# A change to a kernel

A Trainium2 kernel in Tile. Each change is traced through the code before it is run; then its result is given, and at the end why.

## The inputs

From the reference program:

~~~python
D_MODEL = 1024
BATCH = 1
SEQ = 512
DEPTH = 1
N_MEM = 256
NSA_WIDTH = D_MODEL // 2
HG_WIDTH = D_MODEL - NSA_WIDTH
NSA_HEAD_DIM = 64
NSA_HEADS = NSA_WIDTH // NSA_HEAD_DIM
NSA_KV_GROUPS = 2
NSA_HPG = NSA_HEADS // NSA_KV_GROUPS
CMP_BLOCK = 32
CMP_STRIDE = 16
CMP_HIDDEN = 256
SEL_BLOCK = 64
SEL_TOP_N = 16
WINDOW = 512
Q_BLOCK = 128
FORCE_BONUS = 1.0e4
HG_KEY_DIM = 128
HG_VAL_DIM = 128
HG_HEADS = HG_WIDTH // HG_VAL_DIM
HG_CHUNK = 64
XA_HEADS = 4
XA_HEAD_DIM = D_MODEL // XA_HEADS
MOE_GROUPS = 4
MOE_EXPERTS_PER_GROUP = 8
MOE_N_EXPERTS = MOE_GROUPS * MOE_EXPERTS_PER_GROUP
MOE_TOP_K = 2
MOE_D_FF = 512
MOE_BLOCK = 128
DEEPNORM_ALPHA = (2.0 * DEPTH) ** 0.25
DEEPNORM_BETA = (8.0 * DEPTH) ** -0.25
LN_EPS = 1e-5
RMS_EPS = 1e-6
NEG_INF = -1e30
NSA_Q_COLS = NSA_HEADS * NSA_HEAD_DIM
NSA_KV_COLS = NSA_KV_GROUPS * NSA_HEAD_DIM
NSA_GATE_COLS = NSA_HEADS * 3
HG_QF_COLS = HG_HEADS * HG_KEY_DIM
HG_IV_COLS = HG_HEADS * HG_VAL_DIM
~~~

The reference program's inputs, by name, type and shape:

~~~text
x: float32 [1, 512, 1024]
mem: float32 [1, 256, 1024]
w_in: float32 [1, 1024, 3352]
cmp_pe_k: float32 [1, 32, 64]
cmp_pe_v: float32 [1, 32, 64]
cmp_w1_k: float32 [1, 2048, 256]
cmp_w2_k: float32 [1, 256, 64]
cmp_w1_v: float32 [1, 2048, 256]
cmp_w2_v: float32 [1, 256, 64]
nsa_norm_g: float32 [1, 512]
hg_lb_logits: float32 [2, 512]
hg_norm_g: float32 [1, 128]
w_out: float32 [1, 1024, 1024]
ln1_g: float32 [1, 1024]
ln1_b: float32 [1, 1024]
xa_wq: float32 [1, 1024, 1024]
xa_wk: float32 [1, 1024, 1024]
xa_wv: float32 [1, 1024, 1024]
xa_wo: float32 [1, 1024, 1024]
ln2_g: float32 [1, 1024]
ln2_b: float32 [1, 1024]
moe_w_group: float32 [1, 1024, 4]
moe_b_group: float32 [1, 4]
moe_w_expert: float32 [1, 1024, 32]
moe_b_expert: float32 [1, 32]
moe_w_gate: float32 [1, 32, 1024, 512]
moe_w_up: float32 [1, 32, 1024, 512]
moe_w_down: float32 [1, 32, 512, 1024]
ln3_g: float32 [1, 1024]
ln3_b: float32 [1, 1024]
~~~

## The kernel

This version passes the check below. Parts that the changes do not touch are left out, as marked.

~~~python
from contextlib import ExitStack
from itertools import zip_longest
import numpy as np
import concourse.bacc as bacc
import concourse.bass as bass
import concourse.tile as tile
from concourse import mybir
from concourse.bass_utils import run_bass_kernel_spmd
F32 = mybir.dt.float32
F32R = mybir.dt.float32r
BF16 = mybir.dt.bfloat16
I32 = mybir.dt.int32
U8 = mybir.dt.uint8
AF = mybir.ActivationFunctionType
OP = mybir.AluOpType
AX = mybir.AxisListType
P = 128
S = 512
D = 1024
NT = S // P
KD = D // P
NEG = -1e30
ALPHA = 2.0 ** 0.25
LN_EPS = 1e-5
RMS_EPS = 1e-6
NE = 32
SLOTS = 2 * S
# ... lines 28 to 30 left out
NOWHERE = 65536.0
FITS = "a block starts below the number of token-expert pairs, 1024"
def body(ctx, tc, A, out):
    nc = tc.nc
    V, SC, PO, PE, SP = nc.vector, nc.scalar, nc.gpsimd, nc.tensor, nc.sync
    const = ctx.enter_context(tc.tile_pool(name="const", bufs=1))
    lnp = ctx.enter_context(tc.tile_pool(name="lnp", bufs=4))
    psum = ctx.enter_context(tc.tile_pool(name="psum", bufs=1, space=bass.MemoryType.PSUM))
    cA = ctx.enter_context(ExitStack())
    cna = cA.enter_context(tc.tile_pool(name="cna", bufs=1))
    soft = cA.enter_context(tc.tile_pool(name="soft", bufs=2))
    strm = cA.enter_context(tc.tile_pool(name="strm", bufs=3))
    one = cA.enter_context(tc.tile_pool(name="one", bufs=1))
# ... lines 44 to 46 left out
    def slot(tag, name, shape, dt=F32):
# ... lines 48 to 51 left out
    def bank(name, tag=None):
        if tag is None:
            tag = ("ps", "pj", "ps", "ph", "ps", "pj", "ps", "ph")[turn[0] % 8]
            turn[0] += 1
        return psum.tile([P, 512], F32, name=name, tag=tag, bufs=BANKS[tag])
    def f(ap):
        return ap.bitcast(F32)
    def mm(o, l, r, start, stop):
        PE.matmul(o, l, r, start=start, stop=stop, skip_group_check=True)
# ... lines 61 to 64 left out
    def parts(hi, lo, src, scale=None):
# ... lines 66 to 76 left out
    PO.iota(jmp, pattern=[[1, P]], base=0, channel_multiplier=-1, allow_small_or_imprecise_dtypes=True)
    ident = const.tile([P, P], F32, name="ident")
    V.tensor_scalar(ident, jmp, 0.0, None, op0=OP.is_equal)
    identb = cna.tile([P, P], BF16, name="identb")
    V.tensor_scalar(identb, jmp, 0.0, None, op0=OP.is_equal)
    maskb = cna.tile([P, P], BF16, name="maskb")
    V.tensor_scalar(maskb, jmp, 0.0, NEG, op0=OP.is_gt, op1=OP.mult)
    before = const.tile([P, P], BF16, name="before")
    V.tensor_scalar(before, jmp, 0.0, None, op0=OP.is_gt)
    ones = cna.tile([P, P], F32, name="ones")
    PO.memset(ones, 1.0)
    epsr = const.tile([P, 2], F32, name="epsr")
# ... lines 89 to 132 left out
        for _ in proj_parts(ws, rhs, outs):
# ... lines 134 to 143 left out
    def halves_of_banks(name, n, tag=None):
        bs = [bank(name, tag) for _ in range(n // 2)]
# ... lines 146 to 184 left out
    ps = bank("pssm")
# ... lines 186 to 222 left out
    w1 = []
    for jq, tg in enumerate(("r0", "r1", "r2", "x1")):
        w1.append(slot(tg, f"w1{jq}", [2, 4, 256]))
        for s, nm in enumerate(("k", "v")):
# ... lines 227 to 231 left out
    bs, os_ = halves_of_banks("psv", NT)
# ... lines 233 to 239 left out
    ps = bank("psg2")
# ... lines 241 to 244 left out
    SC.activation(G, G, AF.Exp, scale=-1.0)
    V.tensor_scalar(G, G, 1.0, None, op0=OP.add)
# ... lines 247 to 259 left out
    w2 = []
    for s, nm in enumerate(("k", "v")):
# ... lines 262 to 274 left out
    V.tensor_scalar(hu, hu, 0.044715, 1.0, op0=OP.mult, op1=OP.add)
    V.tensor_tensor(hu, hu, hid, OP.mult)
    V.tensor_scalar(hu, hu, -20.0, None, op0=OP.max)
    SC.activation(hu, hu, AF.Exp, scale=-2.0 * float(np.sqrt(2.0 / np.pi)))
    V.tensor_scalar(hu, hu, 1.0, None, op0=OP.add)
    V.reciprocal(hu, hu)
    V.tensor_tensor(hid, hid, hu, OP.mult)
    ps = bank("pshT", "ph")
    for c in range(2):
        PE.transpose(ps[:, c * P:(c + 1) * P], hid[:, c * P:(c + 1) * P], ident)
    hT = spare[:, 256:512].rearrange("p (c t) -> p c t", t=P)
# ... lines 286 to 289 left out
    ps = bank("pskc", "ph")
# ... lines 291 to 294 left out
    for hh in range(8):
# ... lines 296 to 301 left out
        ps = bank("psvc", "ph")
# ... lines 303 to 308 left out
    PO.iota(cval, pattern=[[P, NT], [-16, 32]], base=-31, channel_multiplier=1, allow_small_or_imprecise_dtypes=True)
    V.tensor_scalar(cval, cval, 0.0, None, op0=OP.is_ge)
# ... lines 311 to 315 left out
        ps = bank("psct", "ph")
# ... lines 317 to 320 left out
    for i in range(NT):
        ps = bank("psc2", "ph")
# ... lines 323 to 325 left out
        st = soft.tile([P, 3, 8], F32, name="sct")
# ... lines 327 to 337 left out
        ps = bank("psc3", "ph")
# ... lines 339 to 344 left out
    def nsa_pair(hp, fill=None):
# ... lines 346 to 348 left out
        for b in range(2):
            for r in range(2):
                h = 2 * hp + r
                Pt = soft.tile([P, 1280], F32, name="Pt")
                st = soft.tile([P, 3, 4], F32, name="st")
                for i in range(NT):
# ... lines 355 to 362 left out
                    SC.activation(Pt[:, offp[i]:offp[i] + n], ps[:, 0:n], AF.Exp, bias=st[:, 0, i:i + 1],
                                  accum_out=st[:, 1, i:i + 1])
# ... lines 365 to 368 left out
                for i in range(NT):
                    n = (i + 1) * P
                    V.tensor_scalar(Pt[:, offp[i]:offp[i] + n], Pt[:, offp[i]:offp[i] + n], st[:, 2, i:i + 1], None,
                                    op0=OP.mult)
                PT = soft.tile([P, 1280], F32, name="PT", bufs=3)
                for js in ((0,), (1, 3), (2,)):
                    ps = bank("pspt", "ps")
                    c = 0
                    for j in js:
                        for i in range(j, NT):
                            t = PE.transpose(ps[:, c:c + P], Pt[:, offp[i] + j * P:offp[i] + (j + 1) * P], ident)
                            if fill and i == 0:
                                tc.keep_in_program_order(t)
                            c += P
                    o0 = offt[js[0]]
                    (V.tensor_copy if js[0] == 1 else SC.copy)(PT[:, o0:o0 + c], ps[:, 0:c])
                PTs[r] = PT
                yield
            for j in range(NT):
                for r in range(2):
                    n = (NT - j) * P
                    mm(oT[r * 64:(r + 1) * 64, j * P:S], VN[:, j, b * P + g * 64:b * P + g * 64 + 64],
                       PTs[r][:, offt[j]:offt[j] + n], b == 0 and j == 0, False)
        mm(oT, VC[:, g, hp % 2, :], PcT[:, g, :], False, True)
        SC.copy(ON[:, hp, :], oT)
    Q0 = slot("x0", "Q0", [4, S])
    F_ = slot("r0", "F", [4, S])
    K_ = slot("r1", "K", [4, S])
    def hgrn_f():
        for c in range(2):
            pf = [bank("psf", "pj") for _ in range(2)]
            proj_T(ws, x_rhs, pf)
            hs = slice(2 * c, 2 * c + 2)
            for n in range(2):
                V.tensor_scalar(K_[:, 2 * c + n, :], pf[n], -43.0, None, op0=OP.max)
            SC.activation(K_[:, hs], K_[:, hs], AF.Exp, scale=-1.0)
            SC.activation(K_[:, hs], K_[:, hs], AF.Ln, bias=1.0)
            SC.activation(K_[:, hs], K_[:, hs], AF.Exp, scale=-1.0)
            for n in range(2):
# ... lines 408 to 410 left out
                V.tensor_scalar(K_[:, h], K_[:, h], lb[:, 1, h:h + 1], -1.0, op0=OP.subtract, op1=OP.mult)
    def hgrn_q():
        for c in range(2):
            pf = [bank("psq", "pj") for _ in range(2)]
            proj_T(ws, x_rhs, pf)
            for n in range(2):
                SC.copy(Q0[:, 2 * c + n], pf[n])
    HI = slot("r4", "HI", [NT, 512])
    def hgrn_i():
        for c in range(2):
            bs, os_ = halves_of_banks("psi", NT, "pj")
            proj_N(ws, x_lhs, os_)
            for n in range(2):
                SC.copy(HI[:, 2 * n:2 * n + 2, c * 256:(c + 1) * 256], bs[n].rearrange("p (i c) -> p i c", c=256))
    KL = K_
    OH = Q0
    def hgrn_head(h):
        ATT = cna.tile([P, 1280], F32, name="ATT", bufs=2)
        AD = ATT[:, 0:S].rearrange("p (a t) -> p a t", t=P)
        PO.memset(AD, 0.0)
        def level_out(n, lhs, rhs):
            ps = bank("psl", "ph")
            for a in range(4):
                ts = slice(a * P, (a + 1) * P)
                mm(ps[:, ts], lhs[:, ts], rhs[:, ts], a == 0, a == 3)
            V.copy_predicated(AD, lm[:, n, :].unsqueeze(1).to_broadcast([P, 4, P]),
# ... lines 437 to 440 left out
        for n in range(7):
# ... lines 442 to 447 left out
            V.tensor_tensor(q2[:, :, m:2 * m], q2[:, :, m:2 * m], c2[:, :, 0:1].to_broadcast([P, nb, m]), OP.mult)
            PO.tensor_tensor(k2[:, :, 0:m], k2[:, :, 0:m], c2[:, :, 1:2].to_broadcast([P, nb, m]), OP.mult)
# ... lines 450 to 452 left out
            yield
        QK = soft.tile([P, 3, P], F32, name="QK", tag="Pt")
        Qx, Kx = QK[:, 0:2], QK[:, 2]
        SC.copy(Qx[:, 0, :], qu[:, 2 * P:3 * P])
# ... lines 457 to 459 left out
        ps = bank("psx", "ph")
        mm(ps[:, 0:P], kl[:, 0:P], qu[:, P:2 * P], True, False)
        mm(ps[:, P:3 * P], Kx, qx, False, False)
        mm(ps[:, 3 * P:4 * P], kl[:, 2 * P:3 * P], qu[:, 3 * P:4 * P], False, True)
        ps2 = bank("psx2", "ph")
        mm(ps2[:, 0:2 * P], kl[:, P:2 * P], qx, True, True)
        SC.copy(ATT[:, 4 * P:8 * P], ps)
        SC.copy(ATT[:, 8 * P:10 * P], ps2[:, 0:2 * P])
        po = bank("pso", "ph")
        for j in range(NT):
            hi = HI[:, j, h * P:(h + 1) * P]
            mm(po[:, j * P:(j + 1) * P], hi, AD[:, j, :], j == 0, False)
            if j < 3:
                c = (4 * P, 8 * P, 7 * P)[j]
                mm(po[:, (j + 1) * P:S], hi, ATT[:, c:c + (3 - j) * P], False, j == 2)
        SC.copy(OH[:, h, :], po)
    QU = slot("r2", "QU", [4, S])
    def nsa(hp):
        for _ in nsa_pair(hp):
            pass
    def hgrn(*heads):
        for _ in zip_longest(*[hgrn_head(h) for h in heads]):
            pass
# ... lines 483 to 490 left out
    HG = slot("q0", "HG", [4, S])
    SG = slot("t3", "SG", [4, S])
    def gates():
        for c in range(2):
            pf = [bank("psgt", "pj") for _ in range(2)]
            yield from proj_parts(ws, x_rhs, pf)
# ... lines 497 to 499 left out
    for _ in range(EARLY):
        next(fill)
    hgrn(2, 3)
    def rms(rr, pr, n):
        SC.activation(rr, pr, AF.Ln, scale=1.0 / n, bias=epsr[:, 0:1])
        SC.activation(rr, rr, AF.Exp, scale=-0.5)
    SQ = slot("r1", "SQ", [4, S])
    RR = slot("r4", "RR", [4, S])
    for h in range(4):
        PO.tensor_tensor(SQ[:, h], OH[:, h], OH[:, h], OP.mult)
        pr = bank("psr2", "ph")
        mm(pr, ones, SQ[:, h], True, True)
        rms(RR[:, h], pr, 128)
        V.scalar_tensor_tensor(OH[:, h, :], OH[:, h, :], hgg, RR[:, h], op0=OP.mult, op1=OP.mult)
    HH, HL, NH = (slot(f"t{r}", f"mix{r}", [4, S], F32R) for r in range(3))
    NL = slot("q1", "NL", [4, S], F32R)
    def wcols(nm):
        return [[A[nm][0][:, c * 256:(c + 1) * 256]] for c in range(4)]
    def gated():
        for h in range(0, 4, 2):
            hs = slice(h, h + 2)
            V.tensor_scalar(SG[:, hs], HG[:, hs], -43.0, None, op0=OP.max)
            SC.activation(SG[:, hs], SG[:, hs], AF.Exp, scale=-1.0)
            SC.activation(SG[:, hs], SG[:, hs], AF.Ln, bias=1.0)
            SC.activation(SG[:, hs], SG[:, hs], AF.Exp, scale=-1.0)
            V.tensor_tensor(SG[:, hs], SG[:, hs], HG[:, hs], OP.mult)
            V.tensor_tensor(OH[:, hs], OH[:, hs], SG[:, hs], OP.mult)
            SC.copy(HH[:, hs], OH[:, hs])
            V.tensor_tensor(HL[:, hs], OH[:, hs], f(HH[:, hs]), OP.subtract)
    wo_ = stream(wcols("w_out"), halves=[(0, 1), (1, 1), (0, 0), (1, 0), (2, 1), (2, 0), (3, 1), (3, 0)])
    om = {}
    def out_half(c, hi, lo, first, ends=None):
        w = next(wo_)
        if first:
            om[c] = halves_of_banks("psm", NT, ("pj", "ph", None, None)[c])[1]
        for i, o in enumerate(om[c]):
            ts = slice(i * P, (i + 1) * P)
            for k in range(4):
                mm3(o, hi[:, k, ts], lo[:, k, ts], w[:, 0, k, :], w[:, 1, k, :], first and k == 0 and i % 2 == 0,
                    not first and k == 3)
            if ends:
                ends(i)
            yield
    def fills():
        n = 0
        for _ in fill:
            n += 1
            yield
        gated()
        for _ in ws:
            pass
        for c in range(2):
            yield from out_half(c, HH, HL, True)
    fl = fills()
    def steps():
        for n in FILLS:
            for _ in range(n):
                next(fl)
            yield
    for _ in nsa_pair(3, steps()):
        pass
    for _ in fl:
        pass
    pr = bank("psr", "ps")
    for c in range(4):
        sq = soft.tile([P, S], F32, name="sq", tag="PT", bufs=3)
        if c < 3:
            PO.tensor_tensor(sq, ON[:, c], ON[:, c], OP.mult)
        else:
            SC.activation(sq, ON[:, c], AF.Square)
        mm(pr, ones, sq, c == 0, c == 3)
    rr = soft.tile([P, S], F32, name="rr", tag="PT", bufs=3)
    rms(rr, pr, 512)
    for c in range(4):
        V.scalar_tensor_tensor(ON[:, c, :], ON[:, c, :], nsag[:, c:c + 1], rr, op0=OP.mult, op1=OP.mult)
        SC.copy(NH[:, c], ON[:, c])
        V.tensor_tensor(NL[:, c], ON[:, c], f(NH[:, c]), OP.subtract)
    def bcast_rows(t, names):
        for n, nm in enumerate(names):
            SP.dma_start(t[:, n, :], A[nm].to_broadcast([P, D]))
        return t
    stats = {}
    def statistics(xs, i, c, key, n):
        if (key, i) not in stats:
            stats[key, i] = lnp.tile([P, 4, 6], F32, name="bst")[:, 0:n, :]
        V.bn_stats(stats[key, i][:, c, :], xs)
    def residual(xs, ps, i, c, key):
        V.scalar_tensor_tensor(xs, xs, ALPHA, ps, op0=OP.mult, op1=OP.add)
        statistics(xs, i, c, key, 4)
    def moments(i, key):
        ag = lnp.tile([P, 4], F32, name="bag")
        mean, rs = ag[:, 0:1], ag[:, 2:3]
        V.bn_aggr(ag[:, 0:2], stats[key, i].rearrange("p a b -> p (a b)"))
        V.tensor_scalar(mean, mean, -1.0, None, op0=OP.mult)
        SC.activation(rs, ag[:, 1:2], AF.Ln, bias=epsr[:, 1:2])
        SC.activation(rs, rs, AF.Exp, scale=-0.5)
        return mean, rs, ag[:, 3:4]
    def normalise(xt, mean, rs, shift, gb, spare=False):
        if spare:
            V.tensor_tensor(shift, mean, rs, OP.mult)
            SC.activation(xt, xt, AF.Identity, scale=rs, bias=shift)
            PO.tensor_tensor(xt, xt, gb[:, 0, :], OP.mult)
            PO.tensor_tensor(xt, xt, gb[:, 1, :], OP.add)
        else:
            V.scalar_tensor_tensor(xt, xt, mean, gb[:, 0, :], op0=OP.add, op1=OP.mult)
            V.scalar_tensor_tensor(xt, xt, rs, gb[:, 1, :], op0=OP.mult, op1=OP.add)
    x1 = [slot(f"x{a}", f"x1{a}", [2, D]) for a in range(2)]
    for i in range(NT):
        SP.dma_start(x1[i // 2][:, i % 2, :], A["x"][0, i * P:(i + 1) * P, :])
    gb1 = bcast_rows(slot("r2", "gb1", [2, D]), ("ln1_g", "ln1_b"))
    def tok(x, i):
        return x[i // 2][:, i % 2, :]
    for c, half in ((0, 0), (1, 0), (2, 1), (2, 0), (3, 1), (3, 0)):
        cs = slice(c * 256, (c + 1) * 256)
        for _ in out_half(c, *((HH, HL, True) if half else (NH, NL, False)),
                          None if half else lambda i: residual(tok(x1, i)[:, cs], om[c][i], i, c, 1)):
            pass
    for _ in wo_:
        pass
    for i in range(NT):
        normalise(tok(x1, i), *moments(i, 1), gb1)
    mn = slot("r3", "mn", [2, D])
    for m in range(2):
        SP.dma_start(mn[:, m, :], A["mem"][0, m * P:(m + 1) * P, :])
    mT = [slot(f"r{4 + r}", f"mT{r}", [KD, 256], F32R) for r in range(2)]
    for m in range(2):
        for a in range(2):
            ps = bank("psmt")
            for k in range(4):
                PE.transpose(ps[:, k * P:(k + 1) * P], mn[:, m, (4 * a + k) * P:(4 * a + k + 1) * P], ident)
            ks, ts = slice(4 * a, 4 * a + 4), slice(m * P, (m + 1) * P)
            parts(mT[0][:, ks, ts], mT[1][:, ks, ts], ps.rearrange("p (k t) -> p k t", t=P))
    XV = [slot(f"r{r}", f"XV{r}", [2, D], F32R) for r in range(2)]
    ws = stream(wcols("xa_wv") + wcols("xa_wk") + wcols("xa_wq"))
    for c in range(4):
        bs, os_ = halves_of_banks("psxv", 2)
        proj_N(ws, lambda r, n, m: mT[r][:, n, m * P:(m + 1) * P], os_)
        cs = slice(c * 256, (c + 1) * 256)
        parts(XV[0][:, :, cs], XV[1][:, :, cs], bs[0].rearrange("p (m c) -> p m c", c=256))
    x1T = [[slot(f"t{2 * r + a}", f"x1T{r}{a}", [4, S], F32R) for a in range(2)] for r in range(2)]
    for i in range(NT):
        for a in range(2):
            ps = bank("pst")
            for k in range(4):
                PE.transpose(ps[:, k * P:(k + 1) * P], tok(x1, i)[:, (4 * a + k) * P:(4 * a + k + 1) * P], ident)
            ts = slice(i * P, (i + 1) * P)
            parts(x1T[0][a][:, :, ts], x1T[1][a][:, :, ts], ps.rearrange("p (k t) -> p k t", t=P))
    XK = [slot(f"k{r}", f"XK{r}", [KD, 256], F32R) for r in range(2)]
    for c in range(4):
        ps = [bank("psxk") for _ in range(2)]
# ... lines 650 to 653 left out
    for h in range(4):
        XQ = slot(f"q{h % 2}", "XQ", [2, 2, S], F32R)
        pq = [bank("psxq", "pj") for _ in range(2)]
# ... lines 657 to 660 left out
        st = soft.tile([P, 3, 4], F32, name="st")
        for i in range(NT):
            ps = bank("psxs", "ps")
            for kk in range(2):
                n = 2 * h + kk
                ts = slice(i * P, (i + 1) * P)
                mm3(ps[:, 0:256], XQ[:, 0, kk, ts], XQ[:, 1, kk, ts], XK[0][:, n, :], XK[1][:, n, :], kk == 0, kk == 1)
            V.tensor_reduce(st[:, 0, i:i + 1], ps[:, 0:256], AX.X, OP.max, negate=True)
            SC.activation(Px[:, i, :], ps[:, 0:256], AF.Exp, bias=st[:, 0, i:i + 1], accum_out=st[:, 1, i:i + 1])
        V.reciprocal(st[:, 2, :], st[:, 1, :])
        V.tensor_tensor(Px, Px, st[:, 2, :].unsqueeze(2).to_broadcast([P, NT, 256]), OP.mult)
        PXT = [soft.tile([P, 1280], F32R, name=f"PXT{r}", tag="PT", bufs=3)[:, 0:1024].rearrange("p (m t) -> p m t", t=S)
               for r in range(2)]
        for m in range(2):
            ps = bank("psxp", "ph")
            for i in range(NT):
                PE.transpose(ps[:, i * P:(i + 1) * P], Px[:, i, m * P:(m + 1) * P], ident)
            parts(PXT[0][:, m, :], PXT[1][:, m, :], ps)
        xo = slot(f"r{2 + h}", "XO", [2, 2, S], F32R)
        for kk in range(2):
            n = 2 * h + kk
            ps = bank("psxo", "ph")
            for m in range(2):
                cs = slice(n * P, (n + 1) * P)
                mm3(ps, XV[0][:, m, cs], XV[1][:, m, cs], PXT[0][:, m, :], PXT[1][:, m, :], m == 0, m == 1)
            parts(xo[:, 0, kk, :], xo[:, 1, kk, :], ps)
        XO.append(xo)
    for _ in ws:
        pass
    cR.close()
    wsrc = [(e, kind, hf) for e in range(NE) for kind in "gud" for hf in range(2)]
    W = {}
    ringA = ctx.enter_context(tc.tile_pool(name="ringA", bufs=1, side="right", reuse_waits="tile"))
    ring = [(ringA, n) for n in range(RING_A)]
    cT = ctx.enter_context(ExitStack())
    rt = cT.enter_context(tc.tile_pool(name="rt", bufs=1, side="right", reuse_waits="tile"))
    cL = ctx.enter_context(ExitStack())
    late = cL.enter_context(tc.tile_pool(name="late", bufs=1, side="right", reuse_waits="tile"))
    sent = [0]
    def next_place(shape, name):
        pool, place = ring[sent[0] % len(ring)]
        sent[0] += 1
        return pool.tile([P] + shape, F32, name=name, tag=f"w{place}")
    def pump(n=6):
        for e, kind, hf in wsrc[sent[0]:sent[0] + n]:
            t = next_place([2, D] if kind == "d" else [4, FF], f"w{kind}")
            if kind == "d":
                src = A["moe_w_down"][0, e, hf * 256:(hf + 1) * 256, :]
            else:
                src = A["moe_w_gate" if kind == "g" else "moe_w_up"][0, e, hf * 512:(hf + 1) * 512, :]
            SP.dma_start(t, src.rearrange("(p k) c -> p k c", p=P))
            W[e, kind, hf] = t
    def more(ctx, name, places):
        assert sent[0] == len(ring)
        pool = ctx.enter_context(tc.tile_pool(name=name, bufs=1, reuse_waits="tile"))
# ... lines 716 to 720 left out
    SP.dma_start(wr[:, :, 0:4], A["moe_w_group"][0].rearrange("(k p) c -> p k c", p=P))
    SP.dma_start(wr[:, :, 4:36], A["moe_w_expert"][0].rearrange("(k p) c -> p k c", p=P))
    SP.dma_start(br[:, 0:4], A["moe_b_group"].to_broadcast([P, 4]))
    SP.dma_start(br[:, 4:36], A["moe_b_expert"].to_broadcast([P, 32]))
    gbt = late.tile([P, 4, P], F32, name="gbt", tag="x2T", bufs=2)[0:16, 0, :]
    for n, nm in enumerate(("ln2_g", "ln2_b")):
        SP.dma_start(gbt[8 * n:8 * n + 8, :], A[nm].rearrange("o (k p) -> (o k) p", p=P))
    ps = bank("psgb", "ph")
    PE.transpose(ps[:, 0:16], gbt, ident[:16, :16])
    gcol, sums = scratch[:, 324:340], scratch[:, 340:412]
    V.tensor_copy(gcol, ps[:, 0:16])
    for n in (1, 0):
        t = wr if n == 0 else scratch[:, 412:700].rearrange("p (k c) -> p k c", c=36)
        V.tensor_tensor(t, wr, gcol[:, 8 * n:8 * n + 8].unsqueeze(2).to_broadcast([P, 8, 36]), OP.mult)
        V.tensor_reduce(sums[:, 36 * (1 - n):36 * (2 - n)], t.rearrange("p k c -> p c k"), AX.X, OP.add)
    ps = bank("pssum", "ph")
    mm(ps[:, 0:72], ones, sums, True, True)
# ... lines 738 to 740 left out
    PO.memset(onesb, 1.0)
    route = Router(nc, rt, scratch[:, 412:])
    gb2 = bcast_rows(slot("r0", "gb2", [2, D]), ("ln2_g", "ln2_b"))
    ws = stream(wcols("xa_wo"), place={7: "r1"})
# ... lines 745 to 747 left out
    for c in range(2):
        bs, os_ = halves_of_banks("psm", NT)
        cs = slice(c * 256, (c + 1) * 256)
        proj_N(ws, o_lhs, os_, lambda i: residual(tok(x2, i)[:, cs], os_[i], i, c, 2))
    w4 = [next(ws) for _ in range(4)]
    for _ in ws:
        pass
    pump(RING_A)
    x2d = ctx.enter_context(tc.tile_pool(name="x2d", bufs=1, space=bass.MemoryType.DRAM)).tile([S, D], F32, name="x2d")
    pslg = bank("pslg", "ph")
    def logits(i, a):
        xt = late.tile([P, 4, P], F32, name="x2T", bufs=2)
        ps = bank("psxt", "pj")
        for k in range(4):
            PE.transpose(ps[:, k * P:(k + 1) * P], tok(x2, i)[:, (4 * a + k) * P:(4 * a + k + 1) * P], ident)
        SC.copy(xt, ps.rearrange("p (k t) -> p k t", t=P))
        for k in range(4):
            mm(pslg[:, i * 36:i * 36 + 36], xt[:, k, :], wr[:, 4 * a + k, :], a == 0 and i == 0 and k == 0, a == 1 and k == 3)
    for i in range(NT):
        logits(i, 0)
    for i in range(NT):
        ps = bank("psm", "ps")
        for c in range(2):
            for k in range(KD):
                w = w4[2 * c + k // 4]
                mm3(ps[:, c * 256:(c + 1) * 256], o_lhs(0, k, i), o_lhs(1, k, i), w[:, 0, k % 4, :], w[:, 1, k % 4, :],
                    c == 0 and k == 0, c == 1 and k == KD - 1)
        for c in range(2):
            residual(tok(x2, i)[:, (2 + c) * 256:(3 + c) * 256], ps[:, c * 256:(c + 1) * 256], i, 2 + c, 2)
        logits(i, 1)
        mean, rs, shift = moments(i, 2)
        lg = route.lg[:, i, :]
        V.scalar_tensor_tensor(lg, sums[:, 36:72], mean, pslg[:, i * 36:i * 36 + 36], op0=OP.mult, op1=OP.add)
        V.scalar_tensor_tensor(lg, lg, rs, br, op0=OP.mult, op1=OP.add)
        if i % 2:
            route(i - 1, i + 1)
        normalise(tok(x2, i), mean, rs, shift, gb2, True)
        PO.dma_start(x2d[i * P:(i + 1) * P, :], tok(x2, i))
    cA.close()
    cL.close()
    moe(ctx, tc, A, out, x2, x2d, locals())
class Router:
    def __init__(self, nc, pool, scratch):
        self.nc = nc
        used = [0]
        def t(n, shape, dt=F32):
            return pool.tile([P] + shape, dt, name=n, bufs=1)
        def s(n):
            used[0] += n
            return scratch[:, used[0] - n:used[0]]
        self.io = s(32)
        nc.gpsimd.iota(self.io, pattern=[[1, 32]], base=0, channel_multiplier=0, allow_small_or_imprecise_dtypes=True)
        self.ion = {}
        for n in (4, 32):
            self.ion[n] = s(n)
            nc.vector.tensor_scalar(self.ion[n], self.io[:, 0:n], -float(n), None, op0=OP.add)
        self.ohg = s(4 * NT).rearrange("p (i n) -> p i n", n=4)
        self.em, self.tmp, self.b1, self.b2 = (s(32 * NT).rearrange("p (i n) -> p i n", n=32) for _ in range(4))
        self.idx = s(NT)
        self.lg = t("lg", [NT, 36])
        self.oh = t("oh", [2, NT, 32])
        self.asg, self.below = (t(n, [NT, 32], BF16) for n in ("asg", "below"))
        self.gm, self.m1, self.m2 = (t(n, [NT]) for n in ("gm", "m1", "m2"))
    def __call__(self, i0, i1):
        V, s, k = self.nc.vector, slice(i0, i1), i1 - i0
        def bc(ap, n):
            return ap[:, s].unsqueeze(2).to_broadcast([P, k, n])
        def row(ap, n):
            return ap.unsqueeze(1).to_broadcast([P, k, n])
        def first(vals, mx, n, oh, after=None):
            t = self.tmp[:, s, 0:n]
            V.tensor_tensor(t, vals, bc(mx, n), OP.is_equal)
            V.scalar_tensor_tensor(t, t, -float(n), row(self.io[:, 0:n], n), op0=OP.mult, op1=OP.add)
            V.tensor_reduce(self.idx[:, s], t, AX.X, OP.min)
            V.tensor_tensor(oh[:, s], row(self.ion[n], n), bc(self.idx, n), OP.is_equal)
            if after is not None:
                V.tensor_tensor(after, row(self.ion[n], n), bc(self.idx, n), OP.is_gt)
        gl, el, em = self.lg[:, s, 0:4], self.lg[:, s, 4:36], self.em[:, s]
        V.tensor_reduce(self.gm[:, s], gl, AX.X, OP.max)
        first(gl, self.gm, 4, self.ohg)
        V.tensor_scalar(self.ohg[:, s], self.ohg[:, s], -1.0, -NEG, op0=OP.add, op1=OP.mult)
        V.tensor_tensor(em.rearrange("p i (g e) -> p i g e", e=8), el.rearrange("p i (g e) -> p i g e", e=8),
                        self.ohg[:, s].unsqueeze(3).to_broadcast([P, k, 4, 8]), OP.add)
        V.tensor_reduce(self.m1[:, s], em, AX.X, OP.max)
        oh1, oh2 = self.oh[:, 0], self.oh[:, 1]
        first(em, self.m1, 32, oh1, self.b1[:, s])
        V.scalar_tensor_tensor(em, oh1[:, s], 3.0 * NEG, em, op0=OP.mult, op1=OP.add)
        V.tensor_reduce(self.m2[:, s], em, AX.X, OP.max)
        first(em, self.m2, 32, oh2, self.b2[:, s])
        V.tensor_tensor(self.asg[:, s], oh1[:, s], oh2[:, s], OP.add)
        V.tensor_tensor(self.below[:, s], self.b1[:, s], self.b2[:, s], OP.add)
def moe(ctx, tc, A, out, x2, x2d, env):
    nc = tc.nc
    V, SC, PO, PE, SP = nc.vector, nc.scalar, nc.gpsimd, nc.tensor, nc.sync
    bank, ident, before, onesb, f = (env[k] for k in ("bank", "ident", "before", "onesb", "f"))
    tok, mm, pump, W, route, epsr = (env[k] for k in ("tok", "mm", "pump", "W", "route", "epsr"))
    env["more"](ctx, "ringB", RING_B)
# ... lines 845 to 862 stand in the diff
    PO.memset(XG[:, :, SLOTS:SLOTS + P], 0.0)
    oh, asg = route.oh, route.asg
    psr = bank("psr", "ph")
    for i in range(NT):
        o = psr[:, i * 32:(i + 1) * 32]
        for j in range(i):
            mm(o, onesb, asg[:, j, :], False, False)
        mm(o, before, asg[:, i, :], i == 0, False)
        for j in range(NT):
            mm(o, onesb, route.below[:, j, :], False, False)
    for c, t in ((128, asg), (160, route.below)):
        for j in range(NT):
            mm(psr[:, c:c + 32], onesb, t[:, j, :], False, c == 160 and j == NT - 1)
    pos = gp.tile([P, 2, NT, 32], F32, name="pos")
    d = gp.tile([P, 2, NT], F32, name="d")
    V.tensor_tensor(pos, oh, psr[:, 0:128].rearrange("p (i e) -> p i e", e=32).unsqueeze(1).to_broadcast([P, 2, NT, 32]), OP.mult)
    V.tensor_reduce(d, pos, AX.X, OP.add)
    ge = gp.tile([P, 9, 2 * NT], F32, name="ge")
    V.tensor_tensor(ge, d.rearrange("p n i -> p (n i)").unsqueeze(1).to_broadcast([P, 9, 2 * NT]),
                    c128.unsqueeze(2).to_broadcast([P, 9, 2 * NT]), OP.is_ge)
    sl = gp.tile([P, 2 * NT], F32, name="sl")
    V.tensor_reduce(sl, ge[:, 1:9].rearrange("p c n -> p n c"), AX.X, OP.add)
    V.scalar_tensor_tensor(sl, sl, -128.0, d.rearrange("p n i -> p (n i)"), op0=OP.mult, op1=OP.add)
    V.tensor_tensor(ge[:, 0:8], ge[:, 0:8], ge[:, 1:9], OP.subtract)
    ohs = gp.tile([P, 2 * NT, P], BF16, name="ohs")
    tc_ = gp.tile([P, 2 * NT, 8, 2], BF16, name="tc")
    ps = bank("psid", "ph")
    for n in range(2):
        r = slice(n * NT, n * NT + NT)
# ... lines 892 to 898 stand in the diff
    V.tensor_copy(t2, ps[:, 0:16].rearrange("p (c h) -> p c h", h=2))
    V.tensor_tensor(idx, t2[:, :, 0], t2[:, :, 1], OP.add)
    xgs = []
    for c in range(8):
        xg = gp.tile([P, D], F32, name="xg", bufs=6)
        PO.indirect_dma_start(out=xg, out_offset=None, in_=x2d, in_offset=bass.IndirectOffsetOnAxis(ap=idx[:, c:c + 1], axis=0))
        xgs.append(xg)
    V.tensor_copy(cnt, psr[:, 128:192].rearrange("p (a e) -> p a e", e=32))
    V.tensor_copy(regs[:, 0, :], cnt[0:1, 1])
    V.tensor_copy(regs[:, 1, :], cnt[0:1, 0])
    for c, xg in enumerate(xgs):
        for a in range(2):
            ps = bank("psgt", ("ps", "pj")[a])
            for k in range(4):
                PE.transpose(ps[:, k * P:(k + 1) * P], xg[:, a * 512 + k:(a + 1) * 512:4], ident)
            (SC.copy if a else V.tensor_copy)(XG[:, 4 * a:4 * a + 4, c * P:(c + 1) * P],
                                              ps.rearrange("p (k t) -> p k t", t=P))
# ... lines 916 to 930 stand in the diff
    V.tensor_reduce(gs, gl, AX.X, OP.add)
# ... lines 932 to 953 stand in the diff
        else:
            ps = bank("psgu", "pj")
            gate, up = ps[:, 0:256], ps[:, 256:512]
            hs = hs[:, 0:256]
        for c, kind in enumerate("gu"):
            for k in range(KD):
                w = W[e, kind, k // 4][:, k % 4, :]
                if M == P:
                    mm(ps[kind], xe[:, k, :], w, k == 0, k == KD - 1)
                else:
                    for q in range(2):
                        mm(ps[q * 64:q * 64 + 64, c * 256:c * 256 + 256], xe[:, k, 0:64], w[:, q * 256:q * 256 + 256],
                           k == 0 and c == 0, k == KD - 1 and c == 1)
            if c == 0:
                SC.activation(hs, gate, AF.Silu)
                yield
        V.tensor_tensor(hs, hs, up, OP.mult)
        yield
        pt = bank("psht", "ph")
        n = 4 * M
        if M == P:
            for c in range(4):
                PE.transpose(pt[:, c * P:(c + 1) * P], hs[:, c // 2 * 256 + c % 2:(c // 2 + 1) * 256:2], ident)
        else:
# ... lines 978 to 1001 stand in the diff
        return nc.values_load(regs[0:1, n, e:e + 1], min_val=0, max_val=top, skip_runtime_bounds_check_because=FITS,
                              engines=engines)
    def gather(xe, off, M):
# ... lines 1005 to 1048 stand in the diff
            mine = n, off
            next(now)
            if last:
# ... lines 1052 to 1124 stand in the diff
        "ln3_g", "ln3_b"]
def build(nc, shapes):
    aps = {n: nc.dram_tensor(f"in_{n}_dram", shapes[n], F32, kind="ExternalInput").ap() for n in ARGS}
    o = nc.dram_tensor("out_0_dram", (1, S, D), F32, kind="ExternalOutput").ap()
    with tile.TileContext(nc) as tc, ExitStack() as ctx:
        pass
        body(ctx, tc, aps, o)
def kernel(**inputs):
    arrays = {n: np.ascontiguousarray(inputs[n]) for n in ARGS}
    nc = bacc.Bacc("TRN2", target_bir_lowering=False, num_devices=1)
    build(nc, {n: a.shape for n, a in arrays.items()})
    r = run_bass_kernel_spmd(nc, [{f"in_{n}_dram": a for n, a in arrays.items()}], core_ids=[0])
    return r.results[0]["out_0_dram"]
~~~

## The check

Each version is built for the chip and then run in the instruction-level simulator with its race detector on. The run must end, and the outputs must be finite and agree with the reference within bounds. A version can fail by a data race, a semaphore race, a deadlock, NaN or inf, wrong values, a read of memory that it has not written, or a refusal by the build. The simulator fills memory that was never written with NaN and refuses most reads of bytes that still belong to an earlier tile. Tile gives a tile its slot at its first write; tiles of one tag take their slots in the order in which the code first writes them, while other ready work may be reordered; a deadlock over slots is found when the kernel is built. The race detector takes semaphore waits and drains, with what follows from them, as order. Queue order serves between TensorE's matmuls and transposes, except in the row-tile case below; on another engine it does not order a compute instruction's write after an earlier compute instruction's read, whatever the distance. It also counts as data races, when nothing orders them, two engines on one PSUM bank and 32-partition quadrant, reads included; two matmuls from different row tiles of one tiling mode into one bank and quadrant; and two Pool instructions in which different Q7 cores both read or both write the same 16 partitions, the cores being counted from each operand's start partition. A wait on an engine's compute instruction covers its earlier compute instructions. Most reads of SBUF or PSUM bytes last written under another tensor's name are refused, padding included.

## Change 1, to the kernel above

~~~diff
--- before.py
+++ after.py
@@ -845,18 +845,24 @@
     mc = ctx.enter_context(tc.tile_pool(name="mc", bufs=1, reuse_waits="tile"))
     XG = mc.tile([P, KD, SLOTS + P], F32, name="XG")
     regs = mc.tile([1, 2, 32], I32, name="regs")
-    row = mc.tile([P, 2, NT], I32, name="row")
     cnt = mc.tile([P, 2, 32], F32, name="cnt")
-    to = mc.tile([64, NE], I32, name="to")
     base = mc.tile([P, 8], F32, name="base")
-    weight = mc.tile([P, 2, NT], F32, name="weight")
+    ios = mc.tile([P, P], F32, name="ios")
+    PO.iota(ios, pattern=[[1, P]], base=0, channel_multiplier=0, allow_small_or_imprecise_dtypes=True)
+    pair = mc.tile([P, 2 * NT, 32], F32, name="pair")
+    rank = mc.tile([P, 2 * NT], F32, name="rank")
+    vals = mc.tile([P, 3, 2 * NT], F32, name="vals")
+    eps3 = mc.tile([P, 1], F32, name="eps3")
+    PO.memset(eps3, LN_EPS / ALPHA ** 2)
     ms = ctx.enter_context(tc.tile_pool(name="ms", bufs=1, reuse_waits="tile"))
     cG = ExitStack()
     gp = cG.enter_context(tc.tile_pool(name="gp", bufs=1, reuse_waits="tile"))
     c128 = gp.tile([P, 9], F32, name="c128")
     PO.iota(c128, pattern=[[P, 9]], base=0, channel_multiplier=0, allow_small_or_imprecise_dtypes=True)
-    ios = gp.tile([P, P], BF16, name="ios")
-    PO.iota(ios, pattern=[[1, P]], base=0, channel_multiplier=0, allow_small_or_imprecise_dtypes=True)
+    iosb = gp.tile([P, P], BF16, name="iosb")
+    PO.iota(iosb, pattern=[[1, P]], base=0, channel_multiplier=0, allow_small_or_imprecise_dtypes=True)
+    c1 = gp.tile([P, P], F32, name="c1")[0:1]
+    PO.memset(c1, 1.0)
     tid = gp.tile([P, NT, 2], BF16, name="tid")
     PO.iota(tid[:, :, 0], pattern=[[0, NT]], base=0, channel_multiplier=1, allow_small_or_imprecise_dtypes=True)
     PO.iota(tid[:, :, 1], pattern=[[P, NT]], base=0, channel_multiplier=0, allow_small_or_imprecise_dtypes=True)
@@ -892,7 +898,7 @@
         V.tensor_tensor(tc_[:, r], ge[:, 0:8, r].rearrange("p c i -> p i c").unsqueeze(3).to_broadcast([P, NT, 8, 2]),
                         tid.unsqueeze(2).to_broadcast([P, NT, 8, 2]), OP.mult)
         for i in range(n * NT, n * NT + NT):
-            V.tensor_scalar(ohs[:, i], ios, sl[:, i:i + 1], None, op0=OP.is_equal)
+            V.tensor_scalar(ohs[:, i], iosb, sl[:, i:i + 1], None, op0=OP.is_equal)
             mm(ps[:, 0:16], ohs[:, i], tc_[:, i].rearrange("p c h -> p (c h)"), i == 0, i == 2 * NT - 1)
     idx = gp.tile([P, 8], I32, name="idx")
     t2 = gp.tile([P, 8, 2], F32, name="t2")
@@ -916,15 +922,10 @@
     bi = gp.tile([P, 8], I32, name="bi")
     PO.iota(bi, pattern=[[64, 8]], base=0, channel_multiplier=1)
     V.tensor_copy(base, bi)
-    tf = gp.tile([64, 2, NE], F32, name="tf")
-    V.tensor_scalar(tf[:, 0], cnt[0:64, 0], base[0:64, 0:1], NOWHERE, op0=OP.is_le, op1=OP.mult)
-    V.tensor_scalar(tf[:, 1], cnt[0:64, 1], base[0:64, 0:1], None, op0=OP.add)
-    V.tensor_tensor(to, tf[:, 0], tf[:, 1], OP.add)
-    V.tensor_copy(row, d)
     def bc(ap, n):
         return ap.unsqueeze(2).to_broadcast([P, NT, n])
     gs, gw, ex = (gp.tile([P, NT], F32, name=f"r{n}") for n in range(3))
-    w1, w2 = weight[:, 0], weight[:, 1]
+    w1, w2 = vals[:, 2, 0:NT], vals[:, 2, NT:2 * NT]
     gl = route.lg[:, :, 0:4]
     V.tensor_tensor(gl, gl, bc(route.gm, 4), OP.subtract)
     SC.activation(gl, gl, AF.Exp)
@@ -932,22 +933,88 @@
     V.reciprocal(gw, gs)
     V.tensor_tensor(ex, route.m2, route.m1, OP.subtract)
     SC.activation(ex, ex, AF.Exp)
-    V.tensor_scalar(w1, ex, 1.0, None, op0=OP.add)
+    V.tensor_scalar(w1, ex, 1.0, ALPHA, op0=OP.add, op1=OP.mult)
     V.reciprocal(w1, w1)
     V.tensor_tensor(w1, w1, gw, OP.mult)
     V.tensor_tensor(w2, w1, ex, OP.mult)
+    tf = gp.tile([P, NT], F32, name="tf")
+    PO.iota(tf, pattern=[[P, NT]], base=0, channel_multiplier=1, allow_small_or_imprecise_dtypes=True)
+    ohp = oh.rearrange("p n i e -> p (n i) e")
+    posp = pos.rearrange("p n i e -> p (n i) e")
+    V.tensor_tensor(posp, ohp, cnt[:, 1].unsqueeze(1).to_broadcast([P, 2 * NT, 32]), OP.mult)
+    V.tensor_reduce(rank, posp, AX.X, OP.add)
+    V.tensor_tensor(rank, d.rearrange("p n i -> p (n i)"), rank, OP.subtract)
+    V.tensor_copy(pair, ohp)
+    for n in range(2):
+        r = slice(n * NT, n * NT + NT)
+        V.tensor_copy(vals[:, 0, r], tf)
+        V.tensor_copy(vals[:, 1, r], d[:, 1 - n])
+    gb3 = []
+    for nm in ("ln3_g", "ln3_b"):
+        line = gp.tile([P, D], F32, name="line", tag="xg", bufs=6)[0:1]
+        SP.dma_start(line, A[nm])
+        for h in range(2):
+            t = bank("psgb", "ps")
+            mm(t, c1, line[:, h * 512:h * 512 + 512], True, True)
+            gb3.append(t)
     cG.close()
     env["cT"].close()
     env["more"](ctx, "ringC", RING_C)
     yd = ctx.enter_context(tc.tile_pool(name="yd", bufs=1, space=bass.MemoryType.DRAM)).tile([2 * S, D], F32, name="yd")
-    scattered = []
-    def scatter(Y, idx):
-        t = PO.indirect_dma_start(out=yd, out_offset=bass.IndirectOffsetOnAxis(ap=idx, axis=0), in_=Y, in_offset=None,
-                                  bounds_check=2 * S - 1, oob_is_err=False)
-        for o in scattered:
-            tc.declare_no_dep(t.ins, o, reason="rows of other slots")
-        scattered.append(t.ins)
-    def block(e, xe, hs, hT, Y, idx, M):
+    def tables(n):
+        return (ms.tile([P, KD, P], F32, name="ox"), ms.tile([P, 512], F32, name="oh"), ms.tile([P, 4, n], F32, name=f"t{n}"),
+                ms.tile([P, n], F32, name=f"w{n}"), ms.tile([P, 3, n], I32, name=f"to{n}"))
+    def table(e0, n, first, room):
+        own = base[:, first // 64:first // 64 + 1]
+        v, o, t, w, to = room
+        v = v.rearrange("p k t -> p (k t)")[:, 0:24 * n].rearrange("p (j v e) -> p j v e", v=3, e=n)
+        for c in range(3):
+            V.tensor_tensor(v[:, :, c], pair[:, :, e0:e0 + n], vals[:, c].unsqueeze(2).to_broadcast([P, 2 * NT, n]), OP.mult)
+        ps = bank("pst", "ph")
+        for j in range(0, 2 * NT, 4):
+            V.tensor_scalar(sr[:, j:j + 4], rank[:, j:j + 4], -float(first), None, op0=OP.add)
+            for k in range(4):
+                V.tensor_scalar(o[:, k * P:(k + 1) * P], ios, sr[:, j + k:j + k + 1], None, op0=OP.is_equal)
+                mm(ps[:, 0:3 * n], o[:, k * P:(k + 1) * P], v[:, j + k].rearrange("p v e -> p (v e)"), j + k == 0,
+                   j + k == 2 * NT - 1)
+        tok_, other, w_ = (ps[:, c * n:c * n + n] for c in range(3))
+        count, start = cnt[:, 0, e0:e0 + n], cnt[:, 1, e0:e0 + n]
+        none, early, place, no = (t[:, c] for c in range(4))
+        V.tensor_copy(w, w_)
+        V.tensor_scalar(none, count, own, None, op0=OP.is_le)
+        V.tensor_scalar(place, start, own, None, op0=OP.add)
+        V.tensor_tensor(early, other, place, OP.is_gt)
+        V.tensor_tensor(no, none, early, OP.is_ge)
+        V.scalar_tensor_tensor(to[:, 0], no, NOWHERE, place, op0=OP.mult, op1=OP.add)
+        V.tensor_tensor(no, none, early, OP.max)
+        V.scalar_tensor_tensor(to[:, 1], no, NOWHERE, tok_, op0=OP.mult, op1=OP.add)
+        V.scalar_tensor_tensor(to[:, 2], no, NOWHERE, other, op0=OP.mult, op1=OP.add)
+        return lambda e, M: (w[0:M, e - e0:e - e0 + 1], *(to[0:M, c, e - e0:e - e0 + 1] for c in range(3)))
+    def indirect(out, in_, to=None, of=None, top=S):
+        PO.indirect_dma_start(out=out, in_=in_, out_offset=to and bass.IndirectOffsetOnAxis(ap=to, axis=0),
+                              in_offset=of and bass.IndirectOffsetOnAxis(ap=of, axis=0), bounds_check=top - 1, oob_is_err=False)
+    def room_for_rows():
+        return tuple(ms.tile([P, n], F32, name=t) for t, n in (("xr", D), ("Y", D), ("st", 16)))
+    def rows(at, M, room):
+        xr, Y, st = room
+        indirect(xr[0:M], x2d, of=at[2])
+        indirect(Y[0:M], yd, of=at[3], top=SLOTS)
+        return *room, at
+    def complete(x, st, at, M):
+        mean, var, rs = st[:, 12:13], st[:, 13:14], st[:, 14:15]
+        for h in range(2):
+            V.bn_stats(st[:, 6 * h:6 * h + 6], x[:, h * 512:h * 512 + 512])
+        V.bn_aggr(st[:, 12:14], st[:, 0:12])
+        SC.activation(rs, var, AF.Sqrt, bias=eps3[0:M])
+        for h in range(2):
+            xh = x[:, h * 512:h * 512 + 512]
+            V.scalar_tensor_tensor(xh, xh, mean, gb3[h][0:M], op0=OP.subtract, op1=OP.mult)
+        V.reciprocal(rs, rs)
+        for h in range(2):
+            xh = x[:, h * 512:h * 512 + 512]
+            V.scalar_tensor_tensor(xh, xh, rs, gb3[2 + h][0:M], op0=OP.mult, op1=OP.add)
+        indirect(out[0], x, to=at[2])
+    def block(e, xe, hs, hT, M):
         if M == P:
             ps = {"g": bank("psg", "pj"), "u": bank("psu", "pj")}
             gate, up = ps["g"], ps["u"]
@@ -978,24 +1045,29 @@
             for j in range(2):
                 PE.transpose(pt[:, j * P:(j + 1) * P], hs[:, j:256:2], ident)
         V.tensor_copy(hT[:, 0:n], pt[:, 0:n])
-        yield
+        xr, Y, st, at = yield
+        x, y = xr[0:M], Y[0:M]
+        w = at[0]
+        V.tensor_tensor(x, x, y, OP.add)
         if M == P:
             for h in range(2):
-                ps = bank("psy", "ps")
+                ps = bank("psy", "ph")
                 hh = slice(h * 512, h * 512 + 512)
                 for c in range(4):
                     mm(ps, hT[:, c * P:(c + 1) * P], W[e, "d", c // 2][:, c % 2, hh], c == 0, c == 3)
-                (V.tensor_copy if h else SC.copy)(Y[:, hh], ps)
+                SC.activation(y[:, hh], ps, AF.Copy, scale=w)
         else:
-            ps = bank("psy", "ps")
+            ps = bank("psy", "ph")
             for c in range(4):
                 o = c % 2 * P + c // 2 * 64
                 for q in range(2):
                     mm(ps[q * 64:q * 64 + 64, :], hT[:, o:o + 64], W[e, "d", c // 2][:, c % 2, q * 512:q * 512 + 512],
                        c == 0, c == 3)
             for q in range(2):
-                SC.copy(Y[0:64, q * 512:q * 512 + 512], ps[q * 64:q * 64 + 64, :])
-        scatter(Y[0:M, :], idx[0:M, :])
+                SC.activation(y[:, q * 512:q * 512 + 512], ps[q * 64:q * 64 + 64, :], AF.Copy, scale=w)
+        indirect(yd, y, to=at[1], top=SLOTS)
+        V.tensor_tensor(x, x, y, OP.add)
+        complete(x, st[0:M], at, M)
         yield
     COMPUTE = [mybir.EngineType.PE, mybir.EngineType.DVE, mybir.EngineType.Activation, mybir.EngineType.Pool]
     def reg(n, e, top, engines):
@@ -1005,44 +1077,34 @@
         off = nc.s_assert_within(off, 0, SLOTS, skip_runtime_bounds_check_because=FITS)
         V.tensor_copy(xe[:, :, 0:M], XG[:, :, bass.ds(off, M)])
         return xe
-    def rows(e, b):
-        bs = ms.tile([P, 2], F32, name="bs")
-        first = base[:, 2 * b + 1:2 * b + 2]
-        V.tensor_tensor(bs[:, 1:2], cnt[:, 0, e:e + 1], first, OP.is_le)
-        V.tensor_tensor(bs[:, 0:1], cnt[:, 1, e:e + 1], first, OP.add)
-        idx = ms.tile([P, 1], I32, name="idx", bufs=4)
-        V.scalar_tensor_tensor(idx, bs[:, 1:2], NOWHERE, bs[:, 0:1], op0=OP.mult, op1=OP.add)
-        return idx
-    def later_blocks(e, n, off, b=0, tiles=None):
+    def later_blocks(e, n, off, b=0, room=None):
         with tc.If(n > 64 + b * P):
-            tiles = tiles or (ms.tile([P, KD, P], F32, name="ox"), ms.tile([P, 512], F32, name="oh"),
-                              ms.tile([P, D], F32, name="oy"))
-            xe, hs, y = tiles
-            hT = xe[:, 0:4, :].rearrange("p k t -> p (k t)")
+            room = room or (tables(1), room_for_rows())
+            xe, hs = room[0][0:2]
+            at = table(e, 1, 64 + b * P, room[0])
             def all_of(M):
-                for _ in block(e, gather(xe, off + (64 + b * P), M), hs, hT, y, rows(e, b), M):
-                    pass
+                gather(xe, off + (64 + b * P), M)
+                now = block(e, xe, hs, xe[:, 0:4, :].rearrange("p k t -> p (k t)"), M)
+                for _ in range(3):
+                    next(now)
+                now.send(rows(at(e, M), M, room[1]))
             if b == 0:
                 with tc.If(n > P) as many:
                     all_of(P)
-                    later_blocks(e, n, off, 1, tiles)
+                    later_blocks(e, n, off, 1, room)
                 with many.Else():
                     all_of(64)
             else:
                 all_of(P)
                 if b < 3:
-                    later_blocks(e, n, off, b + 1, tiles)
+                    later_blocks(e, n, off, b + 1, room)
     def numbers(e):
         return reg(0, e, SLOTS, [mybir.EngineType.DVE]), reg(1, e, S, COMPUTE)
-    ys = []
     def first_block(e, off):
-        if e % 2 == 0:
-            ys.append(ms.tile([P, D], F32, name="Y", bufs=2))
         hs, hT = (ms.tile([P, 256], F32, name=t) for t in ("hs", "hT"))
-        r = e % 2 * 64
-        return block(e, gather(ms.tile([P, KD, 64], F32, name="xe", bufs=2), off, 64), hs, hT, ys[-1][r:r + 64, :],
-                     to[:, e:e + 1], 64)
+        return block(e, gather(ms.tile([P, KD, 64], F32, name="xe"), off, 64), hs, hT, 64)
     with tc.manual_schedule(engines=set(COMPUTE)):
+        sr = ms.tile([P, 2 * NT], F32, name="sr")
         off, n = numbers(0)
         last, now = None, first_block(0, off)
         for e in range(NE):
@@ -1052,73 +1114,20 @@
                 next(last)
             if e < NE - 1:
                 off, n = numbers(e + 1)
+                next(now)
                 following = first_block(e + 1, off)
-            next(now)
+            if e == 0:
+                at = table(0, NE, 0, tables(NE))
             if last:
-                next(last)
+                last.send(lines)
                 pump(2)
             later_blocks(e, *mine)
             pump(4)
+            lines = rows(at(e, 64), 64, room_for_rows())
             last, now = now, following
-    place = env["next_place"]
-    x3 = [place([2, D], "x3") for _ in range(2)]
-    gb3 = place([2, D], "gb3")
-    g3, b3 = gb3[:, 0, :], gb3[:, 1, :]
-    line = place([2, D], "line")[0:1]
-    one = place([P], "one")[0:1]
-    root = ms.tile([P, 1], F32, name="root")
-    for n, nm in enumerate(("ln3_g", "ln3_b")):
-        SP.dma_start(line[:, n, :], A[nm])
-    for i in range(NT - 1):
-        SP.dma_start(tok(x3, i), x2d[i * P:(i + 1) * P, :])
-    V.memset(one, 1.0)
-    def last_down():
-        for _ in last:
-            pass
-        behind = tc.keep_in_program_order
-        behind(PO.dma_start(tok(x3, NT - 1), x2d[(NT - 1) * P:NT * P, :]))
-        behind(SC.activation(root, epsr[:, 1:2], AF.Sqrt))
-        for n in range(2):
-            for h in range(2):
-                ps = bank("psgb3", "ps")
-                hh = slice(h * 512, h * 512 + 512)
-                behind(PE.matmul(ps, one, line[:, n, hh], start=True, stop=True))
-                behind(V.tensor_copy(gb3[:, n, hh], ps))
-        for i in range(NT):
-            behind(SC.activation(tok(x3, i), tok(x3, i), AF.Copy, scale=ALPHA))
-    last_down()
-    yg = [place([2, D], "yg") for _ in range(NT)]
-    for i in range(NT):
-        for n in range(2):
-            PO.indirect_dma_start(out=yg[i][:, n, :], out_offset=None, in_=yd,
-                                  in_offset=bass.IndirectOffsetOnAxis(ap=row[:, n, i:i + 1], axis=0))
-    for i in range(NT):
-        xt = tok(x3, i)
-        st = ms.tile([P, 4], F32, name="st", bufs=4)
-        mean, rs, shift = st[:, 0:1], st[:, 1:2], st[:, 2:3]
-        V.scalar_tensor_tensor(xt, yg[i][:, 0, :], weight[:, 0, i:i + 1], xt, op0=OP.mult, op1=OP.add)
-        V.scalar_tensor_tensor(xt, yg[i][:, 1, :], weight[:, 1, i:i + 1], xt, op0=OP.mult, op1=OP.add, accum_out=mean)
-        V.tensor_scalar(mean, mean, -1.0 / D, None, op0=OP.mult)
-        SC.activation(yg[i][:, 0, :], xt, AF.Square, bias=mean, accum_out=rs)
-        SC.activation(rs, rs, AF.Sqrt, scale=1.0 / D, bias=epsr[:, 1:2])
-        if i < 2:
-            V.reciprocal(rs, rs)
-            V.tensor_tensor(shift, mean, rs, OP.mult)
-            SC.activation(xt, xt, AF.Identity, scale=rs, bias=shift)
-            PO.tensor_tensor(xt, xt, g3, OP.mult)
-            if i == 0:
-                PO.tensor_tensor(xt, xt, b3, OP.add)
-                SP.dma_start(out[0, i * P:(i + 1) * P, :], xt)
-        else:
-            V.scalar_tensor_tensor(xt, xt, mean, g3, op0=OP.add, op1=OP.mult)
-            V.reciprocal(rs, rs)
-            for h in range(2):
-                hh = slice(h * 512, h * 512 + 512)
-                V.scalar_tensor_tensor(xt[:, hh], xt[:, hh], rs, b3[:, hh], op0=OP.mult, op1=OP.add)
-                SP.dma_start(out[0, i * P:(i + 1) * P, hh], xt[:, hh])
-    xt = tok(x3, 1)
-    tc.keep_in_program_order(V.tensor_tensor(xt, xt, b3, OP.add))
-    tc.keep_in_program_order(SC.dma_start(out[0, P:2 * P, :], xt))
+        next(last)
+        next(last)
+        last.send(lines)
 ARGS = ["x", "mem", "w_in", "cmp_pe_k", "cmp_pe_v", "cmp_w1_k", "cmp_w2_k", "cmp_w1_v", "cmp_w2_v", "nsa_norm_g",
         "hg_lb_logits", "hg_norm_g", "w_out", "ln1_g", "ln1_b", "xa_wq", "xa_wk", "xa_wv", "xa_wo", "ln2_g", "ln2_b",
         "moe_w_group", "moe_b_group", "moe_w_expert", "moe_b_expert", "moe_w_gate", "moe_w_up", "moe_w_down",
~~~

### Trace

1. The hunks, in order.
   - Hunk 1 drops `row`, `to` and `weight`. It adds `ios` (F32), `pair`, `rank`, `vals` and `eps3` in `mc`, and `iosb`, `c1` in `gp`.
   - Hunk 2 makes `ohs` compare with `iosb`.
   - Hunk 3 puts the routing weights into `vals[:, 2]`.
   - Hunk 4 scales `w1` by 1/ALPHA and fills `rank`, `pair`, `vals`. It loads the ln3 rows into four "ps" banks, `gb3`, and replaces `scatter` by `tables`, `table`, `indirect`, `rows`, `complete`.
   - Hunk 5 moves `psy` to "ph", adds the other pair's row, scatters to `yd`, and normalises and scatters to `out`.
   - Hunk 6 rewrites `later_blocks` and `first_block`; `xe` falls from two buffers to one.
   - Hunk 7 sends the gathered rows into the generators and deletes the final combination.

2. The constants. `iosb` keeps the BF16 iota for `ohs`. `c1` and `line` are tiles whose row 0 alone is written, and the matmul reads only row 0: `[0:1]` by 512 columns into 128 partitions, one 2 KiB bank each. The two `line` tiles share tag "xg" after eight `xg` tiles over six slots, so each waits for earlier transposes. This closes.

3. Does holding four "ps" banks to the end starve another user? `bank("psy", "ps")` becomes "ph", `pst` is "ph", gate and up are "pj", `psht` is "ph". No later printed line asks for "ps". The BANKS counts are left out. `out_half` keeps two "pj" banks and two "ph" banks live at once beside four untagged ones, which fits 2, 2 and 4. No fault is visible.

4. The arithmetic. `w1 = gw / ((1 + ex) * ALPHA)` and `w2 = w1 * ex`, so the completed row is x2 plus the expert sum over ALPHA. LayerNorm with `LN_EPS / ALPHA ** 2` gives the same value as the old form. `cnt[:, 1]` is the expert's start, so `rank = d - start`. `pos` is overwritten only after `d` was reduced from it. These agree.

5. `table(0, NE, 0)`: `v` takes 24*32 = 768 of the 1024 columns of `ox`, and all three `c` planes are written. Eight matmuls add into `ps[:, 0:96]`, start at j+k = 0, stop at 7. For later blocks `first` is 64, 192, 320, 448, so `base` columns 1, 3, 5, 7, within 8. Each DVE instruction here has at most one PSUM tensor input (`other` with `place`, `tok_` with `no`). Legal.

6. The indices. `none` is 1 past the expert's count; `early` is 1 if the other pair lies at a later slot. `to[:, 0]` is `place` only for none = 0, early = 1. `to[:, 1]` and `to[:, 2]` are a real index only when both are 0; otherwise 65536 is added. With `bounds_check=top - 1, oob_is_err=False` such rows move nothing. Each token is therefore completed once, by its later expert.

7. Generator counts. For e < 31 `now` is advanced twice in its iteration, a third time as `last`, then gets `send`. For e = 31 the extra `next(now)` is not run, and the tail has two `next(last)` before `send`. So `send` always meets `xr, Y, st, at = yield`. With one `xe`, the gather of e+1 comes after e's up matmuls, so no circular wait appears. Some lines between are left out.

8. Is `yd` written before a needed gather? Expert e-1 scatters in `last.send(lines)` in iteration e, before `later_blocks(e)` and `rows(at(e, 64), ...)`. The two pairs of a token have different experts, so the earlier slot belongs to an earlier expert. The old `declare_no_dep` is gone, so the Tile dependencies on `yd` and `out` order these. For e = 0 every valid pair is early, so no byte of `yd` is fetched, though the first access of the `yd` tile in code order is a read. What the builder makes of that is not shown; the data order closes.

9. Who writes `xr` and `Y` before `V.tensor_tensor(x, x, y, OP.add)`? In a first block, only `indirect(xr[0:M], x2d, of=at[2])` and `indirect(Y[0:M], yd, of=at[3], top=SLOTS)`. Both are gathers with the 65536 index of step 6. No memset of either tile is printed.

10. First trip, e = 0, M = 64. A token's other expert is always higher than 0, so `early` is 1 for each valid slot; beyond the count `none` is 1. All 64 indices of both gathers are out of range, and nothing is written into `xr[0:64]` or `Y[0:64]`. In iteration 1 `last.send(lines)` runs the add over 64 partitions by 1024 columns of both tiles. No byte there was ever written under the names of these two tiles, as a later block of expert 0 has tiles of its own.

11. Middle trip, e = 15. The mean load is 1024/32 = 32 pairs, so about half the rows are past the count and a further part is early. Those rows of the new `xr` keep what the slot held: at best the earlier expert's `xr`, another tile. Last trip, e = 31: no row is early, but rows past the count are still unfetched.

12. Does another line hide this? The result rows are dropped by the out-of-range scatters, so values in `out` would not suffer: `bn_stats` works per partition. `y` is overwritten by `SC.activation(y..., scale=w)`, but after the first add has read it. So the outputs stay clean while the read itself is of bytes not written, which the check refuses. The deleted code had no such read: its gathers by `row` were all in range, and only its scatter skipped rows.

13. The remaining operands. `SC.activation` reads PSUM partitions 64 to 127 and writes 0 to 63, with `w` on 0 to 63; the old copy shifted likewise. `psy` is read by ScalarE alone, `gb3` by VectorE alone after the matmuls. DMA touches only SBUF and DRAM. Nothing further.

14. Weighing. Step 10 holds on every schedule, for the first expert already, since the skipped rows are decided by the routing order. If the simulator counts a skipped gather row as written, the rest of the change holds together and it would pass. The forecast is a refused read of unwritten or stale `xr` and `Y` rows, ahead of NaN on the way.

Verdict before the run: it reads memory that it has not written, or goes out of bounds (chance of passing: 35 in 100).

### Result

The version deadlocked.

~~~text
DeadlockException: Deadlock detected!
Tile psg_22914 (needed by I-22872, BassTileConditionalBlock from kernel.py::1081) is waiting for a slot of tag 'pj' of pool 'psum' (bufs=2); only 1 of that tag's slots is held (by psgu_22822), but this control-flow block can't start until as many are free as its body uses.
If the tiles on a line above must be live at the same time, raise bufs= for their tag or give some of them another tag.
  line 1144, in kernel: build(nc, {n: a.shape for n, a in arrays.items()})
  line 1138, in build: with tile.TileContext(nc) as tc, ExitStack() as ctx:
~~~

## Trying a fix

The body that cannot start, I-22872, uses two "pj" slots, as `psg` and `psu` of an M == P block in `later_blocks`; `bufs=2`, and `psgu_22822` holds one. `psgu` comes from the M = 64 branch of `block`. Its first advance writes gate and runs Silu; only the second writes up and reads it, after which the bank is free. Hunk 7 put the second `next(now)` under `if e < NE - 1`. At e = 31 `later_blocks(31)` thus comes after one advance, and the second is the first `next(last)` of the tail, behind the conditional: a circle. Step 7 counted the advances right but missed the bank. The second advance must precede `later_blocks` for every e, still before the next gather into the single `xe`. The tail then needs one `next(last)`, so that `send` meets its yield.

~~~diff
--- before.py
+++ after.py
@@ -1115,5 +1115,6 @@
             if e < NE - 1:
                 off, n = numbers(e + 1)
-                next(now)
+            next(now)
+            if e < NE - 1:
                 following = first_block(e + 1, off)
             if e == 0:
@@ -1126,5 +1127,4 @@
             lines = rows(at(e, 64), 64, room_for_rows())
             last, now = now, following
-        next(last)
         next(last)
         last.send(lines)
~~~

Every expert now finishes with `psgu` before its conditional blocks, so both "pj" slots can be freed for `psg` and `psu`. Expert 31 gets two advances in the loop, one in the tail and then `send`, the same count as the others; the order for e < 31 is unchanged. No tile or byte is added. The open risk is steps 9 to 11: skipped gather rows of `xr` and `Y` may be refused as unwritten, which the deadlock at build time would have hidden. Chance of passing: 62 in 100.

The patched version passed the check.

The run confirms that the build finds slots and that the check raises no second fault, including the risk of steps 9 to 11; the patched version was not run on a chip. The patch cures the fault for the check: `psgu` has its last reader before the conditional. It gives up no part of the change, and trips before e = 31 keep their order. A `next(now)` for e = 31 alone, directly before `later_blocks(e, *mine)`, would by the same reasoning be another place.

## Why change 1 failed

The rule is the message's: a control-flow block "can't start until as many are free as its body uses". A bank whose last reader stands behind that block in the manual order cannot be freed in time. Before the change an unconditional `next(now)` in every trip issued `V.tensor_tensor(hs, hs, up, OP.mult)`, the bank's last reader, ahead of `later_blocks(e, *mine)`.

On a chip. The build stops while the instructions are being ordered, so no program exists and nothing reaches a chip.

The trace in hindsight. Step 7 went wrong. It noted "For e = 31 the extra `next(now)` is not run", yet used this only to count advances up to `send`; which PSUM bank stays live across `later_blocks` was never asked. Step 3 named gate and up in "pj", but asked only whether "ps" was starved. It was also wrong that `out_half` holds four untagged banks beside the two "pj" and two "ph" ones: its columns 2 and 3 come one after the other, behind the second halves of 0 and 1, and untagged banks take turns over "ps", "pj" and "ph".

The printed code had the sum. Four `gb3` banks in "ps" stay held, `out_half` keeps two "pj" and two "ph" banks live, and the Trainium skill's PSUM page gives eight banks. That leaves two for "pj", and an M = 128 block needs both. Step 7 also wrote that lines between were left out, but the loop is complete across the kernel text and the diff.

Steps 12 and 14 forecast a refused read of skipped `xr` and `Y` rows. The patched version keeps those gathers and the add unchanged and was not refused, so the check did not object there. Nor did it object to the point that step 8 left open, a first access to `yd` that is a read. Why it did not is not shown.

To carry over. When a change moves a generator's advance under a condition, list, for every trip that the condition treats differently, which tiles still have a use to come at each `tc.If`, and compare the free slots of each tag with as many as the body uses, as the message puts it.
